# A change to a kernel

A Trainium2 kernel in raw Bass. Each change is traced through the code before it is run; then its result is given, and at the end why.

## The inputs

From the reference program:

~~~python
D_MODEL = 1024
BATCH = 1
SEQ = 256
DEPTH = 2
HEAD_DIM = 64
ATTN_Q_HEADS = 8
ATTN_KV_HEADS = 2
ATTN_GROUP = ATTN_Q_HEADS // ATTN_KV_HEADS
ATTN_WIDTH = ATTN_Q_HEADS * HEAD_DIM
ATTN_KV_WIDTH = ATTN_KV_HEADS * HEAD_DIM
WINDOW = 128
ATTN_BLOCK = 128
RWKV_HEADS = 8
RWKV_WIDTH = RWKV_HEADS * HEAD_DIM
DECAY_LORA = 64
ICLR_LORA = 64
GATE_LORA = 128
RWKV_SIZES = (RWKV_WIDTH, RWKV_WIDTH, RWKV_WIDTH, DECAY_LORA, ICLR_LORA, GATE_LORA)
RWKV_COLS = sum(RWKV_SIZES)
RWKV_LN_EPS = 64e-5
RET_HEADS = 8
RET_WIDTH = RET_HEADS * HEAD_DIM
RET_CHUNK = 128
ROPE_BASE = 10000.0
N_BRANCH = 3
IN_SIZES = (ATTN_WIDTH, ATTN_KV_WIDTH, ATTN_KV_WIDTH, RWKV_COLS,
            RET_WIDTH, RET_WIDTH, RET_WIDTH, RET_WIDTH, N_BRANCH * D_MODEL)
IN_WIDTH = sum(IN_SIZES)
D_FF = -((-8 * D_MODEL) // (3 * 256)) * 256
NORM_EPS = 1e-6
DEPTH_2 = 1
MIX_WIDTH = D_MODEL
MLSTM_WIDTH = MIX_WIDTH // 2
MLSTM_HEADS = 4
MLSTM_HEAD_DIM = MLSTM_WIDTH // MLSTM_HEADS
MLSTM_CHUNK = 128
def setup_inputs(seed=0):
    out = dict(first_inputs(seed))
    for name, value in second_inputs(seed + 1).items():
        if name != "x":
            out[name + "_2"] = value
    return out
def setup_inputs(seed=0):
    import zlib
    import numpy as np
    out = dict(_drawn_inputs(seed))
    spreads = {}
    factors = {'attn_q_norm_g': 8.0,
     'attn_k_norm_g': 8.0,
     'attn_sinks': 29.424,
     'rwkv_w2': 8.0,
     'rwkv_k_k': 7.343,
     'rwkv_k_a': 4.51,
     'rwkv_lnx_g': 4.644,
     'rwkv_lnx_b': 4.991,
     'b_ada_2': 2.696,
     'g_mix_2': 5.49,
     'conv_qk_b_2': 34.292,
     'mlstm_norm_g_2': 8.0,
     'conv_hy_b_2': 3.012,
     'hy_freq_2': 5.851,
     'hyena_norm_g_2': 8.0,
     'g_ffn_2': 5.645,
     'g_final_2': 8.007}
    for name, (base, spread) in spreads.items():
        noise = np.random.default_rng([zlib.crc32(name.encode()), seed]).standard_normal(out[name].shape)
        drawn = base * np.exp(spread * noise) if base else spread * noise
        out[name] = jnp.asarray(drawn.astype(out[name].dtype))
    for name, factor in factors.items():
        out[name] = (out[name] * factor).astype(out[name].dtype)
    return out
~~~

## The kernel

This version passes the check below. Parts that the changes do not touch are left out, as marked.

~~~python
import math
from contextlib import ExitStack
import numpy as np
import concourse.bass as bass
import concourse.mybir as mybir
from concourse.alu_op_type import AluOpType as ALU
F32 = mybir.dt.float32
U32 = mybir.dt.uint32
F32R = mybir.dt.float32r
ACT = mybir.ActivationFunctionType
AX = mybir.AxisListType.X
P = 128
T = 256
TT = T // P
# ... lines 15 to 18 left out
HEADS = 8
# ... lines 20 to 29 left out
B_AK, B_AV, B_R, B_K, B_V, B_LORA, B_GD, B_AQ, B_RQ, B_RK, B_RV, B_RG, B_GATE = (
    0, 1, 2, 6, 10, 14, 15, 16, 20, 24, 28, 32, 36)
RW_BLOCKS = 14
H2, DH2 = 4, 128
EXPERTS, CAP, F_E = 16, 32, 2048
# ... lines 35 to 67 left out
BLOCK = 1 << BASE_LEVEL
# ... lines 69 to 75 left out
    before = sum(2 if m in TILED else 1 for m in SPLIT if m < n)
# ... lines 77 to 79 left out
C_ID, C_ONES, C_BD, C_PERM, C_DUP, C_COS, C_SIN = 0, 128, 256, 384, 512, 768, 1024
C_LVL = 1280
C_GRAM = C_LVL + (LEVELS - BASE_LEVEL) * P
C_CAUSAL = C_GRAM + 512
C_BAND = C_CAUSAL + P
# ... lines 85 to 90 left out
D_CS, D_CI, D_MASK, D_Z, D_SEL, D_IOTA, D_TOK, D_NT = 0, 1024, 2048, 3072, 3328, 3840, 4096, 4098
# ... lines 92 to 117 left out
        at = C_LVL + (n - BASE_LEVEL) * P
# ... lines 119 to 166 left out
def pack_second(a):
    rows = lambda v: np.concatenate([v, np.zeros((P - v.shape[0],) + v.shape[1:], v.dtype)], axis=0)
    b = a["b_in_2"][0]
    bias = np.concatenate([b[:2048], b[2064:]])
# ... lines 171 to 176 left out
def build(nc, io):
    ctx = ExitStack()
    with ctx:
# ... lines 180 to 196 left out
        small = sb("small", [P, 64])
        tri = sb("tri", [P, 2 * TT * HEADS * P])
        solve_tmp = sb("solve_tmp", [P, 144])
# ... lines 200 to 203 left out
        bias = sb("bias", [P, 4])
        PS = ctx.enter_context(nc.psum_tensor("PS", [P, 8, 512], F32))
        def w_(at, *dims):
            n = 1
            for d in dims:
                n *= d
            v = work[:, at:at + n]
            if len(dims) == 2:
                v = v.rearrange("p (a b) -> p a b", b=dims[1])
            if len(dims) == 3:
                v = v.rearrange("p (a b c) -> p a b c", b=dims[1], c=dims[2])
            if len(dims) == 4:
                v = v.rearrange("p (a b c d) -> p a b c d", b=dims[1], c=dims[2], d=dims[3])
            return v
# ... lines 218 to 229 left out
        ident, ones, bd = con[:, C_ID:C_ID + P], con[:, C_ONES:C_ONES + P], con[:, C_BD:C_BD + P]
        perm = con[:, C_PERM:C_PERM + P]
        epsc, lnxc, onec = bias[:, 0:1], bias[:, 1:2], bias[:, 2:3]
        X1, X2, X3 = (w_(n * 1024, HB, T) for n in range(3))
        W1S = w_(2048, HEADS, P)
        LM, Q1 = (tri[:, n * TT * HEADS * P:(n + 1) * TT * HEADS * P].rearrange("p (u s) -> p u s", s=P) for n in range(2))
        Q0 = w_(0, TT * HEADS, P)
        LP = proj[:, B_K:B_K + 4, :].rearrange("p a b -> p (a b)").rearrange("p (c i) -> p c i", i=BLOCK)
        XB = proj[:, B_LORA:B_LORA + 2, :].rearrange("p a b -> p (a b)").rearrange("p (i c) -> p i c", c=BLOCK // 2)
        KK, AT = w_(3072, HB, T), w_(4096, HB, T)
        AR = w_(5120, HB, TT, 2, P)
        GT, Y = w_(7168, HB, T), w_(8192, HB, T)
        GM = w_(9216, HEADS, 3 * P)
        SHIFT = w_(0, RW_BLOCKS, T)
        VTOK, BKT = w_(13312, TT, 512), w_(14336, 2, 512)
        RHS, U, ST = w_(2048, HEADS, HD), w_(2560, HEADS, HD), w_(15872, HB, 2, HD)
        MID, SC, MIDE = small[:, 0:8].rearrange("p (a b) -> p a b", b=TT), small[:, 8:12], small[:, 12:16]
        MX, MM, SK, SUM = small[:, 16:24], small[:, 24:32], small[:, 32:40], small[:, 40:48]
        ATS, SCO, PT = w_(0, 5, T), w_(9216, 1024), w_(10240, HEADS, P)
        KDUP, VATT = w_(1280, 2, T), w_(1792, TT, P)
        DEC, SM = tri[:, 0:HEADS * 3 * P].rearrange("p (h s) -> p h s", s=3 * P), w_(3072, HEADS, 3 * P)
        ROT = w_(12288, HB, T)
        GATED = w_(6144, HB, T)
        VRET, XR = w_(14336, TT, 512), w_(14336, HB, T)
        SQ, STD, RSTD = w_(5120, KD, T), w_(0, T), w_(256, T)
# ... lines 255 to 286 left out
        mod_rows = w_(15360, 512)
# ... lines 288 to 309 left out
        layer_sems = range(z_ready.num, oc_ready.num + 1)
        assert sorted(s.num for s in L.values()) == list(layer_sems)
# ... lines 312 to 322 left out
        def hrow(h):
            return slice(HD * (h % 2), HD * (h % 2) + HD)
        def matrix(t, h):
            return HEADS * t + HEADS // 2 * (h % 2) + h // 2
        c2 = w_(12288, D_WORK)
        c3 = cond.rearrange("p k n -> p (k n)")[:, 0:D_N - D_WORK]
        p2 = w_(16384, P2_N)
# ... lines 330 to 333 left out
        MASK2 = c2[:, D_MASK:D_MASK + 1024]
        FILT, KF = w_(0, TT, 4, 512), w_(4096, TT, 2, 2, 512)
        HYW3, DELTA = w_(8192, 2048), w_(10240, 2048)
        YF = w_(10240, TT, 2, 512)
        TMP = w_(8192, 4, 512)
        WIN = proj[:, 56:60, :].rearrange("p a b -> p (a b)").rearrange("p (a b) -> p a b", b=512)
        ZTOK = WIN
# ... lines 341 to 353 stand in the diff
        XS = proj[:, 8:24, :].rearrange("p e (k s) -> p e k s", s=CAP)
        XSE = proj[:, 24, :].rearrange("p (k s) -> p k s", s=CAP)
        PICK = rounded("pick", "proj", 25 * T, [TT, 512])
        GE = proj[:, 29, :]
        flat = lambda a: proj[:, a:a + 2, :].rearrange("p a b -> p (a b)")
        HSE, HE, HTE, YE = flat(32), flat(34), flat(36), flat(38)
# ... lines 360 to 368 left out
        E2F = w_(0, 4, T)
        G_STAT = stat[:, 0:4 * TT]
        more_slots = w_(0, 4, SLOT)
# ... lines 372 to 381 left out
            return tri[:, 0:SLOT] if at == RING else more_slots[:, at - RING - 1, :]
        def place_full(m):
            return place_sems[PLACES[turn(m) % RING_E]]
        def expert_full(pair, m):
            return PLACE_BASE[PLACES[turn(m) % RING_E]] + 16 * (PAIR * EXPERT_SLOTS // RING_E * pair + turn(m) // RING_E + 1)
        def first_slot(m):
# ... lines 388 to 394 stand in the diff
            moe_sum vec2 out_done place6 place7 h2_scaled z_conv ye_last""".split()
        again = list(L.values())
# ... lines 397 to 403 stand in the diff
         moe_sum, vec2, out_done, place6, place7, h2_scaled, z_conv, ye_last) = (S[n] for n in names2)
        BASE2 = START + LAYERS * LAYER_BLOCKS
        FULL2 = 32 * LAYERS * LAYER_SLOTS // RING
        place_sems = ring_full + [place6, place7]
        PLACE_BASE = [FULL2 + 32 * 5, FULL2 + 32 * 3, FULL2 + 32 * 4] + [0] * (RING_E - RING)
        def out_place(n):
# ... lines 410 to 414 left out
        def second_sync(sp, load, by_rows):
# ... lines 416 to 480 left out
            for n, last in enumerate(OUT_ENDS):
                k = slice(OUT_ENDS[n - 1] + 1 if n else 0, last + 1)
# ... lines 483 to 487 left out
        def second_tensor(pe):
            nt = nc.tensor
            def token_sums(bank, x, lo=0, hi=2, last=2):
                for t in range(TT):
                    for k in range(lo, hi):
                        mm = nt.matmul(PS[:, bank + t, 0:1], x[:, k, P * t:P * (t + 1)], ones[:, 0:1], start=(k == 0), stop=(k == last - 1))
                return mm
            def token_rows(bank):
                for t in range(TT):
                    mm = nt.transpose(PS[:, bank, T + P * t:T + P * (t + 1)], N_STAT[:, t:t + 1].broadcast_to([P, P]), ident)
                mm.then_inc(ss2, 1)
            def four_columns(bank, src, signal):
                for b in range(4):
                    for t in range(TT):
                        c = TT * b + t
                        mm = nt.matmul(PS[:, bank, c:c + 1], src[:, b, P * t:P * (t + 1)], ones[:, 0:1], start=True, stop=True)
                mm.then_inc(signal, 1)
            def four_rows(bank, n):
                pe.wait_ge(r_rs, n)
                for b in range(4):
                    for t in range(TT):
                        c, at = TT * b + t, T * (b % 2) + P * t
                        mm = nt.transpose(PS[:, bank + b // 2, at:at + P], G_STAT[:, c:c + 1].broadcast_to([P, P]), ident)
                mm.then_inc(r_wide, 1)
            def product(q, weight, moving, kn, n_blocks=2, m=P, scaled=None):
                if q >= 2:
                    if q - 2 < 16:
                        pe.wait_ge(act2, q - 1)
# ... lines 516 to 563 left out
            def mlstm():
                pe.wait_ge(act2, 8)
                pe.wait_ge(kf_out, 6)
                for t in range(TT):
                    for b in range(H2):
                        mm = nt.transpose(PS[:, 4 + t, P * b:P * (b + 1)], proj[:, 8 + b, P * t:P * (t + 1)], ident)
                mm.then_inc(m_tr, 1)
# ... lines 571 to 604 stand in the diff
                n = q - 16
                for k in range(lo, hi):
                    at = 2048 * (n % 2) + 256 * k + P * b
                    mm = nt.matmul(PS[:, OUT_BANK[n], T * b:T * (b + 1)], ring[:, out_place(n), at:at + P], hT[:, k, :],
                                   start=(k == 0), stop=(k == KD - 1))
# ... lines 610 to 625 stand in the diff
                            mm = nt.matmul(PS[:, 2 + 2 * kt + s, :], CS[:, t, s, P * kt:P * (kt + 1)], ZTOK[:, t, :], start=(t == 0), stop=(t == 1))
                        return mm
                    for kt in range(TT):
                        if kt == 1:
                            pe.wait_ge(cat_ready if o else m_h, 1 if o else H2)
                        spectrum(kt, 0)
                        spectrum(kt, 1).then_inc(u2_ready, 1)
# ... lines 633 to 652 left out
                for k in range(KD):
                    nt.matmul(PS[:, 5, 0:EXPERTS], mod[:, 24 + k:25 + k].broadcast_to([P, P]), wrt[:, k, :], start=(k == 0), stop=(k == KD - 1))
                for odd in range(2):
                    for half in range(2):
                        c = EXPERTS + 4 * odd
                        nt.matmul(PS[64 * half:64 * half + 64, 5, c:c + 4], ident[:, odd::2], mod[:, 24 + half:32:2], start=True, stop=True)
                pe.wait_ge(r_sq, 2)
                four_columns(2, E2F, r_ss)
            def out():
# ... lines 662 to 664 left out
                pe.wait_ge(act2, 16)
# ... lines 666 to 683 left out
            def route():
# ... lines 685 to 691 left out
                def turned_tokens(lo, hi):
                    for i in range(lo, hi):
                        t, g = i // 2, i % 2
                        for b in range(4):
                            mm = nt.transpose(PS[:, 4 + i, P * b:P * (b + 1)], TOKENS[:, 4 * g + b, P * t:P * (t + 1)], ident)
# ... lines 697 to 699 left out
                for t in range(TT):
                    mm = nt.transpose(PS[0:EXPERTS, 3, P * t:P * (t + 1)], LOG[:, t, :], ident)
# ... lines 702 to 707 left out
                nt.matmul(PS[:, 3, :], ones[0:EXPERTS, :], DIAG[0:EXPERTS, :], start=True, stop=True).then_inc(row_ready, 1)
                pe.wait_ge(topk_done, 2)
                for a in range(2):
                    mm = nt.matmul(PS[:, 2, EXPERTS * a:EXPERTS * (a + 1)], REP[:, a, :, :].rearrange("p a b -> p (a b)"),
                                   ident[0:EXPERTS, 0:EXPERTS], start=True, stop=True)
# ... lines 713 to 733 left out
            def turned(e):
                pe.wait_ge(he_ready, e + 1)
                for c in range(4):
                    mm = nt.transpose(PS[:, 4, P * c:P * (c + 1)], HE[:, c::4], ident)
# ... lines 738 to 760 left out
            def scatter(lo, hi):
                for b in range(lo, hi):
                    src = (YE, YE2)[b // 4]
# ... lines 764 to 837 left out
        def second_scalar(act):
            na = nc.scalar
            def root(n):
                act.wait_ge(ss2, (1, 3, 4)[n - 1])
                at = (2, 6, 2)[n - 1]
                na.activation(N_STAT, PS[:, at:at + TT, 0], ACT.Sqrt, bias=epsc, scale=1.0 / D).then_inc(std2, 1)
            def shifted():
                for k in range(KD):
                    act.wait_ge(h2_scaled, k + 1)
                    na.activation(hT[:, k, :], hT[:, k, :], ACT.Identity, bias=mod[:, k:k + 1]).then_inc(h2_ready, 1)
            def four_roots(n):
                act.wait_ge(r_ss, n)
                na.activation(G_STAT, PS[:, 2, 0:4 * TT], ACT.Sqrt, bias=epsc, scale=1.0 / P).then_inc(r_std, 1)
# ... lines 851 to 853 left out
            def proj_out(lo, hi):
                for q in range(lo, hi):
                    act.wait_ge(block_done, BASE2 + q + 1)
                    at = IN2_BLOCKS[q // 2]
                    for b in range(2):
                        if at is None:
                            n = 2 * (q % 2) + b
                            ins = na.activation(G4[0:H2, n, :], PS[0:H2, q % 2, T * b:T * (b + 1)], ACT.Identity,
                                                bias=p2[0:H2, P2_BG + n:P2_BG + n + 1])
                        else:
                            n = at + 2 * (q % 2) + b
                            ins = na.activation(proj[:, n, :], PS[:, q % 2, T * b:T * (b + 1)], ACT.Sigmoid if at == 12 else ACT.Identity,
                                                bias=p2[:, P2_BIN + n:P2_BIN + n + 1])
                    ins.then_inc(act2, 1)
            def filter_windows(lo, hi):
                for i in range(lo, hi):
# ... lines 870 to 872 left out
                    na.activation(WIN[:, i % 2, :], DELTA[:, 512 * c:512 * (c + 1)], ACT.Exp, scale=c3[:, D_NT - D_WORK + t:D_NT - D_WORK + t + 1]).then_inc(f_win, 1)
            def filter_spectra(lo, hi):
                for i in range(lo, hi):
                    o, s, kt = i // 4, i // 2 % 2, i % 2
                    act.wait_ge(kf_ready, i + 1)
                    na.activation(KF[:, kt, o, s, :], PS[:, 4 + i % 4, :], ACT.Copy).then_inc(kf_out, 1)
# ... lines 879 to 892 left out
            na.activation(LF[0:H2], LF[0:H2], ACT.Exp, scale=-1.0).then_inc(ln_rows, 1)
            act.wait_ge(ln_rows, 1)
            na.activation(LF[0:H2], LF[0:H2], ACT.Ln, bias=onec[0:H2, :]).then_inc(ln_rows, 1)
# ... lines 896 to 898 left out
            proj_out(7, 8)
            filter_spectra(4, 8)
            act.wait_ge(m_tr, 1)
            for t in range(TT):
                na.activation(VT2[:, t, :], PS[:, 4 + t, :], ACT.Copy).then_inc(m_out, 1)
            act.wait_ge(rows_ready, 2)
# ... lines 905 to 916 stand in the diff
                    act.wait_ge(z_tr, 2 * o + t + 1)
                    na.activation(ZTOK[:, t, :], PS[:, 6 + t if o else (7, 0)[t], :], ACT.Copy).then_inc(z_out, 1)
                if o == 0:
                    act.wait_ge(m_h, H2)
                    na.activation(E2F, HS2, ACT.Square).then_inc(r_sq, 1)
                    four_roots(1)
            four_roots(2)
            na.activation(LOG_SHIFT, PS[:, 5, 0:EXPERTS], ACT.Copy)
            na.activation(TOKEN_SHIFT, PS[:, 5, EXPERTS:EXPERTS + KD], ACT.Copy)
# ... lines 926 to 929 left out
            na.activation(bias[:, 3:4], onec, ACT.Exp)
            act.wait_ge(rt_max, 1)
            na.activation(LOG, LOG, ACT.Exp).then_inc(rt_exp, 1)
# ... lines 933 to 937 left out
            na.activation(IG.rearrange("p a b -> p (a b)"), PS[:, 2, 0:32], ACT.Copy).then_inc(ix_out, 1)
            for k in range(KD):
                act.wait_ge(xs_psum, k + 1)
                na.activation(XS[:, :, k, :], banks(4 + k % 4, 1, EXPERTS, CAP), ACT.Identity, bias=TOKEN_SHIFT[:, 4 * (k % 2) + k // 2:4 * (k % 2) + k // 2 + 1]).then_inc(xs_out, 1)
            with act.Fori(0, EXPERTS) as e:
# ... lines 943 to 945 left out
                na.activation(HTE, PS[:, 4, :], ACT.Copy).then_inc(ht_out, 1)
            na.activation(bias[:, 3:4], onec, ACT.Sqrt)
            for n in range(4):
                x = slice(2 * n, 2 * n + 2)
                act.wait_ge(moe_sum, n + 1)
                na.activation(SQ2[:, x, :], xT[:, x, :], ACT.Square).then_inc(sq2, 1)
                if n == 0:
                    act.wait_ge(expert_slots, EXPERT_SLOTS * (EXPERTS + 1))
                    na.activation(YE2, PS[:, 4, :], ACT.Copy).then_inc(ye_last, 1)
            root(3)
        def second_vector(dve):
            nv = nc.vector
            count = [0]
            def link(ins):
                count[0] += 1
                ins.then_inc(vec2, 1)
                dve.wait_ge(vec2, count[0])
            def add_squares(sq, n):
                x = slice(2 * n, 2 * n + 2)
# ... lines 965 to 971 left out
            def token_roots(n):
                dve.wait_ge(std2, n)
                return nv.reciprocal(N_STAT, N_STAT)
# ... lines 975 to 1002 left out
            def conv(dst, src, w, b, lo, hi, blocks):
                tap = lambda i, j: p2[:, w + blocks * j + i:w + blocks * j + i + 1]
                u = lambda i: proj[:, src + i, :]
# ... lines 1006 to 1015 left out
                if src == 0:
# ... lines 1017 to 1019 left out
            def mlstm():
                f = G4[0:H2, 1::2, :]
                i_ = G4[0:H2, 0::2, :]
                lf, bb, aa, nm, emr, zer = (a[0:H2] for a in (LF, BB, AA, NM, EMR, ZER))
                dve.wait_ge(act2, 6)
# ... lines 1025 to 1030 left out
                link(nv.tensor_tensor_scan(bb[:, 0, :], zer[:, 0, :], lf[:, 0, :], 0.0, ALU.add, ALU.add))
                link(nv.tensor_tensor_scan(bb[:, 1, ::-1], zer[:, 0, :], lf[:, 1, ::-1], 0.0, ALU.add, ALU.add))
                link(nv.tensor_tensor(aa, i_, bb, ALU.subtract))
                link(nv.tensor_tensor_scan(nm[:, 0, :], zer[:, 0, :], aa[:, 0, :], NEG, ALU.add, ALU.max))
                nv.tensor_tensor_scan(nm[:, 1, ::-1], zer[:, 0, :], aa[:, 1, ::-1], NEG, ALU.add, ALU.max).then_inc(rows_ready, 1)
                dve.wait_ge(rows_ready, 1)
                link(nv.tensor_tensor(emr, bb, nm, ALU.add))
# ... lines 1038 to 1068 stand in the diff
                dve.wait_ge(r_std, n)
                nv.reciprocal(G_STAT, G_STAT).then_inc(r_rs, 1)
            def group_norm(n, x, gain, at, gate):
                dve.wait_ge(r_wide, n)
                wide = banks((4, 6)[n - 1], 2, 4, T)
                for b in range(4):
                    ins = nv.scalar_tensor_tensor(hT[:, at + b, :], x[:, b, :], p2[:, gain + b:gain + b + 1], wide[:, b, :], ALU.mult, ALU.mult)
# ... lines 1076 to 1080 left out
            def hyena():
                z = HX2[:, 8:12, :]
                dve.wait_ge(m_h, H2)
                for o in range(2):
                    for kt in range(TT):
                        dve.wait_ge(u2_ready, TT * o + kt + 1)
                        x, f = PS[:, 2 + 2 * kt:4 + 2 * kt, :], KF[:, kt, o, :, :]
                        for n, (a, b) in enumerate(((0, 0), (1, 1), (0, 1), (1, 0))):
# ... lines 1089 to 1095 left out
                    for half in range(2):
# ... lines 1097 to 1102 left out
                        nv.tensor_tensor(zh, zh, HX2[:, 4 * o + half:4 * o + 4:2, :], ALU.mult).then_inc(z_ready2, 1)
                        dve.wait_ge(z_ready2, 2 * o + half + 1)
# ... lines 1105 to 1108 left out
                    if o == 0:
                        dve.wait_ge(act2, 16)
# ... lines 1111 to 1119 left out
            def low_tokens(lo, hi):
                for i in range(lo, hi):
                    t, c = i // 2, slice(512 * (i % 2), 512 * (i % 2) + 512)
# ... lines 1123 to 1125 left out
            def route():
                m, s = ST4[:, 0:TT], ST4[:, TT:2 * TT]
                wide = lambda a: a.unsqueeze(2).broadcast_to([P, TT, EXPERTS])
# ... lines 1129 to 1134 left out
                nv.tensor_tensor(LOG, LOG, wide(m), ALU.subtract).then_inc(rt_max, 1)
# ... lines 1136 to 1138 left out
                link(nv.reciprocal(s, s))
                nv.tensor_tensor(LOG, LOG, wide(s), ALU.mult).then_inc(rt_prob, 1)
# ... lines 1141 to 1157 left out
                eye = ident[0:EXPERTS, 0:EXPERTS].unsqueeze(2).broadcast_to([EXPERTS, EXPERTS, CAP])
                nv.tensor_tensor(DIAG[0:EXPERTS, :].rearrange("p (e s) -> p e s", s=CAP), eye,
                                 IDXF.unsqueeze(1).broadcast_to([EXPERTS, EXPERTS, CAP]), ALU.mult).then_inc(diag_ready, 1)
                for a, src in enumerate((IDXF, VAL)):
                    ins = nv.tensor_copy(REP[:, a, :, :], src.unsqueeze(1).broadcast_to([EXPERTS, 4, CAP]))
# ... lines 1163 to 1174 left out
            def experts():
# ... lines 1176 to 1203 left out
                for n, b in enumerate((6, 7, 0, 1)):
# ... lines 1205 to 1229 left out
            for n, last in enumerate(OUT_ENDS):
                k = slice(OUT_ENDS[n - 1] + 1 if n else 0, last + 1)
                wide = PS[:, 4, T:2 * T].unsqueeze(1).broadcast_to([P, k.stop - k.start, T])
                nv.tensor_tensor(hT[:, k, :], hT[:, k, :], wide, ALU.mult).then_inc(h2_ready, 1)
        block = ctx.enter_context(nc.Block())
        @block.sync
        def _(sp):
            def load(slot, pieces):
                for dst, src in pieces:
                    sp.dma_start(dst, src).then_inc(ring_full[slot], 16)
# ... lines 1240 to 1279 left out
        def _(pool):
            pool.memset(bias[:, 0:1], EPS).then_inc(bias_set, 1)
            pool.memset(bias[:, 1:2], LNX_EPS).then_inc(bias_set, 1)
            pool.memset(bias[:, 2:3], 1.0).then_inc(bias_set, 1)
            for l in range(LAYERS):
# ... lines 1285 to 1290 left out
                pool.memset(w_(9216, 2048), 0.0).then_inc(gm_zero, 1)
                pool.wait_ge(block_done, done(l, N_PROJ - 1))
                pool.memset(w_(9216 + 2048, 1024), 0.0).then_inc(gm_zero, 1)
# ... lines 1294 to 1306 left out
        def _(pe):
# ... lines 1308 to 1520 left out
            def rwkv_grams(t):
# ... lines 1522 to 1529 left out
                for h in range(HEADS):
                    bk = 2 + h % 2 + 2 * (h // 2 % 2)
# ... lines 1532 to 1537 left out
            def rwkv_levels(l):
# ... lines 1539 to 1541 left out
                for lev in range(BASE_LEVEL, LEVELS):
                    last = lev == LEVELS - 1
                    for pair in range(0, GROUPS, 2):
# ... lines 1545 to 1552 left out
                        for g in (pair, pair + 1):
# ... lines 1554 to 1557 left out
                            for i in range(4):
                                bk, c = 2 + 2 * (g % 2) + i // 2, 2 * P * (i % 2)
# ... lines 1560 to 1651 left out
            def rwkv_norm_and_retention(l):
                def scores(lo, hi):
                    for i in range(lo, hi):
                        h = SCORE_HEADS[i]
                        o, b, bk = hrow(h), h // 2, 2 + h % 2 + 2 * (h // 2 % 2)
# ... lines 1657 to 1679 left out
                for h in range(HEADS):
# ... lines 1681 to 1683 left out
                    bk, c = 2 + b // 2, T * (b % 2)
# ... lines 1685 to 1694 left out
            def mix(l, br, lo, hi):
                src, at, ready = ((proj, B_AQ, oa_out), (Y, 0, ob_ready), (proj, B_RQ, oc_ready))[br]
# ... lines 1697 to 1787 left out
        def _(act):
# ... lines 1789 to 1798 left out
            def high_weights(l, *slots):
                for n in slots:
# ... lines 1801 to 1806 left out
                    na.activation(high(n)[:, w], ring[:, n % RING, w], ACT.Copy).then_inc(high_ready, 1)
# ... lines 1808 to 1822 left out
            def norm_root(m):
                act.wait_ge(ss_ready, m + 1)
                na.activation(STD, PS[:, 2, 0:T], ACT.Sqrt, bias=epsc, scale=1.0 / D).then_inc(std_ready, 1)
# ... lines 1826 to 1829 left out
            def lora_outputs():
                for n, (dst, col) in enumerate(((X1, PL_W0), (AT, PL_A0))):
                    act.wait_ge(lora_done, n + 1)
                    for b in range(HB):
                        na.activation(dst[:, b, :], PS[:, 2 + 2 * n + b // 2, T * (b % 2):T * (b % 2 + 1)], ACT.Sigmoid,
                                      bias=par[:, col + b:col + b + 1]).then_inc(lora_out, 1)
                act.wait_ge(lora_done, 3)
                for n in range(2):
                    na.activation(GT[:, 2 * n:2 * n + 2, :].rearrange("p a b -> p (a b)"), PS[:, 6 + n, :], ACT.Copy).then_inc(lora_out, 1)
            def rwkv_prep():
# ... lines 1840 to 1842 left out
                for t in range(TT):
                    na.activation(VTOK[:, t, :], PS[:, 4 + t, :], ACT.Copy).then_inc(tok_out, 1)
            def rwkv_exponentials():
                act.wait_ge(cum_ready, 2)
                na.activation(X1[:, :, :], X1[:, :, :], ACT.Exp, scale=-KAPPA).then_inc(exps_ready, 1)
                na.activation(X3[:, :, :], X2[:, :, :], ACT.Exp, scale=-KAPPA).then_inc(exps_ready, 1)
                act.wait_ge(exps_ready, 2)
                na.activation(X2[:, :, :], X2[:, :, :], ACT.Exp, scale=KAPPA).then_inc(exps_ready, 1)
                na.activation(MIDE, MID[:, :, 1], ACT.Exp, scale=-KAPPA).then_inc(exps_ready, 1)
            def rwkv_decayed():
                act.wait_ge(tok_ready, 2)
                for n in range(2):
                    na.activation(BKT[:, n, :], PS[:, 6 + n, :], ACT.Copy).then_inc(tok_out, 1)
            def rwkv_blocks_transposed(t):
                act.wait_ge(tq_ready, t + 1)
                for n in range(2):
                    g = 2 * t + n
                    na.activation(Q0[:, 4 * g:4 * g + 4, :].rearrange("p a b -> p (a b)"), PS[:, 6 + n, :], ACT.Copy).then_inc(q0_ready, 1)
            def rwkv_chunk(t):
# ... lines 1862 to 1864 left out
                for odd in range(2):
                    na.activation(RHS[:, odd::2, :], banks(6 + odd, 1, HB, HD), ACT.Copy).then_inc(rhs_out, 1)
                act.wait_ge(u_ready, t + 1)
                na.activation(U[:, :, :].rearrange("p a b -> p (a b)"), PS[:, 2, :], ACT.Copy).then_inc(u_out, 1)
                act.wait_ge(y_ready, t + 1)
                na.activation(Y[:, :, P * t:P * (t + 1)], banks(3, 1, HB, P), ACT.Copy).then_inc(y_out, 1)
            def rwkv_norm():
                act.wait_ge(vr_ready, 1)
                for t in range(TT):
                    na.activation(VRET[:, t, :], PS[:, t, :], ACT.Copy).then_inc(vr_out, 1)
                act.wait_ge(ln_ss, 2)
                na.activation(LN_STAT, PS[:, 6, 0:4 * HB], ACT.Sqrt, bias=lnxc, scale=1.0 / HD).then_inc(ln_std, 1)
            def attention(l):
                act.wait_ge(att_ss, 1)
                na.activation(ATT_STAT, PS[:, 2, 0:4 * (HB + 1)], ACT.Sqrt, bias=epsc, scale=1.0 / HD).then_inc(att_std, 1)
                act.wait_ge(att_tr, 1)
                na.activation(VATT[:, :, :].rearrange("p a b -> p (a b)"), PS[:, 6, 0:T], ACT.Copy).then_inc(att_kv, 1)
# ... lines 1882 to 1884 left out
                na.activation(KDUP[:, :, :].rearrange("p a b -> p (a b)"), PS[:, 5, :], ACT.Copy).then_inc(att_kv, 1)
                proj_out(l, 21, 22)
                tile_highs(l, 24)
                for r, (t, heads) in enumerate(ROUNDS):
                    act.wait_ge(sc_max, r + 1)
                    na.activation(SCO, SCO, ACT.Exp).then_inc(sc_exp, 1)
                    na.activation(SK[:, 0:len(heads)], SK[:, 0:len(heads)], ACT.Exp).then_inc(sc_exp, 1)
# ... lines 1892 to 1896 left out
                    na.activation(PT[:, :, :].rearrange("p a b -> p (a b)"), banks(6, 2), ACT.Copy).then_inc(pt_out, 1)
# ... lines 1898 to 1900 left out
                    na.activation(proj[:, B_AQ + b0:B_AQ + b1, P * t:P * (t + 1)],
                                  PS[:, 4, P * b0:P * b1].rearrange("p (a b) -> p a b", b=P), ACT.Copy).then_inc(oa_out, 1)
            def retention():
                act.wait_ge(oc_psum, 1)
                na.activation(proj[:, B_RQ:B_RQ + HB, :].rearrange("p a b -> p (a b)"), banks(2, 2), ACT.Copy).then_inc(oc_out, 1)
                act.wait_ge(oc_ss, 1)
                na.activation(OC_STAT, PS[:, 2, 0:4 * HB], ACT.Sqrt, bias=epsc, scale=1.0 / HD).then_inc(oc_std, 1)
# ... lines 1908 to 1928 left out
            for lo, hi in FIRST_COLUMNS:
# ... lines 1930 to 1932 left out
                na.activation(first_columns(high_0, lo, hi), first_columns(ring[:, 0, :], lo, hi), ACT.Copy).then_inc(high_ready, 1)
# ... lines 1934 to 2004 left out
        def _(dve):
            nv = nc.vector
            count = [0]
            def link(ins):
                count[0] += 1
                ins.then_inc(vec_order, 1)
                dve.wait_ge(vec_order, count[0])
# ... lines 2012 to 2048 left out
            def norm_scale(m):
                dve.wait_ge(std_ready, m + 1)
                nv.reciprocal(RSTD, STD).then_inc(rstd_ready, 1)
# ... lines 2052 to 2078 left out
            def rwkv_prep(l):
# ... lines 2080 to 2095 left out
                nv.tensor_tensor(x2c, x2c, mid.unsqueeze(2).broadcast_to([P, 8, P]), ALU.subtract).then_inc(cum_ready, 1)
# ... lines 2097 to 2121 left out
            def rwkv_triangles(t):
                mask = con[:, C_GRAM:C_GRAM + P].bitcast(U32).unsqueeze(1).broadcast_to([P, 4, P])
                dve.wait_ge(lm_zero, 1)
                dve.wait_ge(l_ready, t + 1)
                for n in range(2):
                    nv.copy_predicated(LM[:, HEADS * t + 4 * n:HEADS * t + 4 * n + 4, :], mask, banks(4 + 2 * t + n, 1, 4, P)).then_inc(l_taken, 1)
            def diagonal_blocks(lo, hi):
                dve.wait_ge(l_taken, GROUPS)
                for n in range(lo, hi):
                    c = slice(BLOCK * n, BLOCK * (n + 1))
                    src = LM[c, :, c].rearrange("p u c -> p c u").unsqueeze(2).broadcast_to([BLOCK, BLOCK, 2, TT * HEADS])
# ... lines 2133 to 2153 left out
            def rwkv_grams(t):
# ... lines 2155 to 2158 left out
                mask = con[:, C_GRAM + P:C_GRAM + 4 * P].bitcast(U32)
                for h in range(HEADS):
# ... lines 2161 to 2163 left out
                    nv.copy_predicated(GM[:, h, :], mask, PS[:, 2 + h % 2 + 2 * (h // 2 % 2), 0:3 * P]).then_inc(gram_taken, 1)
# ... lines 2165 to 2212 left out
            def attention(l):
# ... lines 2214 to 2246 left out
                for rnd, (t, heads) in enumerate(ROUNDS):
                    n, w = len(heads), P * (t + 1)
                    s = SCO.rearrange("p (a b) -> p a b", b=w)
                    wide = lambda a: a[:, 0:n].unsqueeze(2).broadcast_to([P, n, w])
                    mask = con[:, C_BAND:C_BAND + w] if t else con[:, C_CAUSAL:C_CAUSAL + P]
# ... lines 2252 to 2268 left out
                    nv.tensor_tensor(s, s, wide(SUM), ALU.mult).then_inc(p_ready, 1)
# ... lines 2270 to 2281 left out
            def rwkv_norm_and_retention(l):
                def scores(lo, hi):
# ... lines 2284 to 2477 left out
~~~

## The check

Each version is built for the chip and then run in the instruction-level simulator with its race detector on. The run must end, and the outputs must be finite and agree with the reference within bounds. A version can fail by a data race, a semaphore race, a deadlock, NaN or inf, wrong values, a read of memory that it has not written, or a refusal by the build. The simulator fills memory that was never written with NaN and refuses most reads of bytes that still belong to an earlier tile. The race detector takes semaphore waits and drains, with what follows from them, as order. Queue order serves between TensorE's matmuls and transposes, except in the row-tile case below; on another engine it does not order a compute instruction's write after an earlier compute instruction's read, whatever the distance. It also counts as data races, when nothing orders them, two engines on one PSUM bank and 32-partition quadrant, reads included; two matmuls from different row tiles of one tiling mode into one bank and quadrant; and two Pool instructions in which different Q7 cores both read or both write the same 16 partitions, the cores being counted from each operand's start partition. A wait on an engine's compute instruction covers its earlier compute instructions. Most reads of SBUF or PSUM bytes last written under another tensor's name are refused, padding included.

## Change 1, to the kernel above

~~~diff
--- before.py
+++ after.py
@@ -341,13 +341,16 @@
         YT_BANK = [6, 0, 7, 1]
         OUT_BANK = [3, 1, 0, 1]
         OUT_ENDS = [3, 5, 7]
-        E2, EMS, NUM = w_(0, 2, TT, T), w_(1024, 2, T), w_(1536, 2, T)
+        E2, SMASK, NUM = w_(0, 2, TT, T), w_(1024, 2, 2, P), w_(1536, 2, T)
+        ON_DIAGONAL, OFF_DIAGONAL = slice(0, 4, 3), slice(1, 7, 5)
         HS2 = w_(2048, H2, T)
         LF, BB = (tri[:, n * 512:(n + 1) * 512].rearrange("p (a b) -> p a b", b=T) for n in range(2))
         VT2 = proj[:, 48:52, :].rearrange("p a b -> p (a b)").rearrange("p (a b) -> p a b", b=512)
         G4 = proj[:, 52:56, :]
         AA, NM, EMR, ZER = (proj[:, b:b + 2, :] for b in (0, 2, 4, 6))
-        ACOL = small[:, 0:16].rearrange("p (d t h) -> p d t h", t=TT, h=H2)
+        COLS = solve_tmp[:, 0:32]
+        ACOL, ECOL = (COLS[:, c:c + 16].rearrange("p (d t h) -> p d t h", t=TT, h=H2) for c in (0, 16))
+        RCOL = solve_tmp[:, 32:36]
         gs1, gs2 = small[:, 16:24], small[:, 24:32]
         QK2, HX2 = proj[:, 28:36, :], proj[:, 36:48, :]
         tok_high, tok_low = rounded("tok_high", "proj", 0, [TT, D]), rounded("tok_low", "proj", 49 * T, [TT, D])
@@ -388,7 +391,7 @@
             return m + 1 if m < EXTRA else m
         names2 = """two_loaded f_hid f_arg f_sin f_abs f_win f_h f_filt f_sum kf_ready kf_out
             sq2 ss2 std2 h2_ready act2 dve2 conv_ready conv_act gate_rows ln_rows rows_ready em_rows
-            m_tr m_out m_s m_em m_emo m_arg m_exp m_w m_num m_h
+            m_tr m_out m_s m_em m_den m_rs m_arg m_exp m_w m_num m_h
             z_tr z_out u2_ready yf_ready yt_ready z_ready2 r_sq r_ss r_std r_rs r_wide cat_ready
             tok2 tok2_out tok2_low rt_logit rt_max rt_exp rt_prob rt_tr topk_done ix_ready ix_out diag_ready row_ready pick_ready xs_psum xs_out
             expert_slots xs_staged ge_ready hs_ready he_ready ht_ready ht_out ye_ready scattered
@@ -397,7 +400,7 @@
         S = {n: again[i - 1] if 0 < i <= len(again) else sem(n) for i, n in enumerate(names2)}
         (two_loaded, f_hid, f_arg, f_sin, f_abs, f_win, f_h, f_filt, f_sum, kf_ready, kf_out,
          sq2, ss2, std2, h2_ready, act2, dve2, conv_ready, conv_act, gate_rows, ln_rows, rows_ready, em_rows,
-         m_tr, m_out, m_s, m_em, m_emo, m_arg, m_exp, m_w, m_num, m_h,
+         m_tr, m_out, m_s, m_em, m_den, m_rs, m_arg, m_exp, m_w, m_num, m_h,
          z_tr, z_out, u2_ready, yf_ready, yt_ready, z_ready2, r_sq, r_ss, r_std, r_rs, r_wide, cat_ready,
          tok2, tok2_out, tok2_low, rt_logit, rt_max, rt_exp, rt_prob, rt_tr, topk_done, ix_ready, ix_out, diag_ready, row_ready, pick_ready, xs_psum, xs_out,
          expert_slots, xs_staged, ge_ready, hs_ready, he_ready, ht_ready, ht_out, ye_ready, scattered,
@@ -571,34 +574,59 @@
                 project(8, 9)
                 pe.wait_ge(m_out, 2)
                 pe.wait_ge(rows_ready, 2)
-                for d in range(2):
-                    for t in range(TT):
-                        at = 4 * (2 * d + t)
-                        mm = nt.transpose(PS[:, 5, at:at + 4], AA[0:H2, d, P * t:P * (t + 1)], ident[0:H2, 0:H2])
+                for n, src in enumerate((AA, EMR)):
+                    if n:
+                        pe.wait_ge(em_rows, 1)
+                    for d in range(2):
+                        for t in range(TT):
+                            at = 16 * n + 4 * (2 * d + t)
+                            mm = nt.transpose(PS[:, 5, at:at + 4], src[0:H2, d, P * t:P * (t + 1)], ident[0:H2, 0:H2])
                 mm.then_inc(m_tr, 1)
-                pe.wait_ge(em_rows, 1)
                 pe.wait_ge(conv_act, 1)
                 pe.wait_ge(kf_out, 8)
                 for h in range(H2):
                     if h:
-                        pe.wait_ge(m_h, h)
+                        pe.wait_ge(m_exp, h)
                     sel = c2[0:H2, D_SEL + P * h:D_SEL + P * (h + 1)]
-                    nt.matmul(PS[:, 3, :], sel, NM[0:H2, :, :].rearrange("p a b -> p (a b)"), start=True, stop=True)
-                    nt.matmul(PS[:, 4, :], sel, EMR[0:H2, :, :].rearrange("p a b -> p (a b)"), start=True, stop=True).then_inc(m_em, 1)
+                    nt.matmul(PS[:, 3, :], sel, NM[0:H2, :, :].rearrange("p a b -> p (a b)"), start=True, stop=True).then_inc(m_em, 1)
                     for j in range(TT):
                         mm = nt.matmul(PS[:, 2, T * j:T * (j + 1)], QK2[:, 4 + h, P * j:P * (j + 1)], QK2[:, h, :], start=True, stop=True)
                     mm.then_inc(m_s, 1)
                     project(9 + 2 * h, 10 + 2 * h)
                     pe.wait_ge(m_w, h + 1)
+                    if h:
+                        pe.wait_ge(m_h, h)
                     for d in range(2):
-                        for j in range(TT):
-                            nt.matmul(PS[:, 5, T * d:T * (d + 1)], VT2[:, j, P * h:P * (h + 1)], E2[:, d, j, :], start=(j == 0), stop=(j == 1))
+                        for t in range(TT):
+                            c, reach = TT * d + t, range(t, TT) if d else range(t + 1)
+                            for j in reach:
+                                mm = nt.matmul(PS[:, 4, c:c + 1], E2[:, d, j, P * t:P * (t + 1)], ones[:, 0:1],
+                                               start=(j == reach[0]), stop=(j == reach[-1]))
+                    mm.then_inc(m_den, 1)
                     for d in range(2):
-                        for j in range(TT):
-                            mm = nt.matmul(PS[:, 6, T * d:T * (d + 1)], ones, E2[:, d, j, :], start=(j == 0), stop=(j == 1))
-                    mm.then_inc(m_num, 1)
+                        far, near = (1, 0) if d else (0, 1)
+                        nt.matmul(PS[:, 5, T * d:T * (d + 1)], VT2[:, far, P * h:P * (h + 1)], E2[:, d, far, :], start=True, stop=False)
+                        mm = nt.matmul(PS[:, 5, T * d + P * near:T * d + P * (near + 1)], VT2[:, near, P * h:P * (h + 1)],
+                                       E2[:, d, near, P * near:P * (near + 1)], start=False, stop=True)
                     if h < H2 - 1:
                         project(10 + 2 * h, 11 + 2 * h)
+                    else:
+                        z_turned(0)
+                    pe.wait_ge(m_rs, h + 1)
+                    for c in range(4):
+                        mm = nt.transpose(PS[:, 6, P * c:P * (c + 1)], RCOL[:, c:c + 1].broadcast_to([P, P]), ident)
+                    mm.then_inc(m_num, 1)
+            def z_turned(o):
+                if o == 0:
+                    pe.wait_ge(z_conv, 1)
+                    pe.wait_ge(act2, 15)
+                for t in range(TT):
+                    for i, b in enumerate((0, 2, 1, 3)):
+                        if o and t == 0 and i % 2 == 0:
+                            pe.wait_ge(z_ready2, i // 2 + 1)
+                        bk = 6 + t if o else (7, 0)[t]
+                        mm = nt.transpose(PS[:, bk, P * b:P * (b + 1)], HX2[:, 8 + b, P * t:P * (t + 1)], ident)
+                    mm.then_inc(z_tr, 1)
             def out_loaded(n):
                 pe.wait_ge(ring_full[out_place(n)], out_full(n))
             def out_part(q, b, lo, hi):
@@ -610,16 +638,8 @@
                 return mm
             def hyena():
                 for o in range(2):
-                    if o == 0:
-                        pe.wait_ge(z_conv, 1)
-                        pe.wait_ge(act2, 15)
-                    for t in range(TT):
-                        for i, b in enumerate((0, 2, 1, 3)):
-                            if o and t == 0 and i % 2 == 0:
-                                pe.wait_ge(z_ready2, i // 2 + 1)
-                            bk = 6 + t if o else (7, 0)[t]
-                            mm = nt.transpose(PS[:, bk, P * b:P * (b + 1)], HX2[:, 8 + b, P * t:P * (t + 1)], ident)
-                        mm.then_inc(z_tr, 1)
+                    if o:
+                        z_turned(1)
                     def spectrum(kt, t):
                         pe.wait_ge(z_out, 2 * o + t + 1)
                         for s in range(2):
@@ -905,12 +925,18 @@
             na.activation(EMR[0:H2], EMR[0:H2], ACT.Exp, scale=-1.0).then_inc(em_rows, 1)
             proj_out(8, 9)
             act.wait_ge(m_tr, 2)
-            na.activation(small[:, 0:16], PS[:, 5, 0:16], ACT.Copy).then_inc(m_out, 1)
+            na.activation(COLS, PS[:, 5, 0:32], ACT.Copy).then_inc(m_out, 1)
+            act.wait_ge(m_out, 3)
             for h in range(H2):
                 act.wait_ge(m_em, h + 1)
-                na.activation(EMS.rearrange("p a b -> p (a b)"), PS[:, 4, :], ACT.Copy).then_inc(m_emo, 1)
+                for d in range(2):
+                    far = slice(P * (1 - d), P * (2 - d))
+                    na.activation(E2[:, d, d, far], PS[:, 3, T * d:T * (d + 1)][:, far], ACT.Exp, bias=ACOL[:, d, d, h:h + 1])
                 act.wait_ge(m_arg, h + 1)
-                na.activation(E2, E2, ACT.Exp).then_inc(m_exp, 1)
+                for d in range(2):
+                    x = E2[:, d, :, :].rearrange("p j t -> p (j t)").rearrange("p (q s) -> p q s", s=P)[:, ON_DIAGONAL, :]
+                    ins = na.activation(x, x, ACT.Exp)
+                ins.then_inc(m_exp, 1)
                 proj_out(9 + 2 * h, min(11 + 2 * h, 16))
             for o in range(2):
                 for t in range(TT):
@@ -1038,31 +1064,39 @@
                 nv.tensor_scalar(nm, nm, -1.0, None, ALU.mult).then_inc(rows_ready, 1)
                 dve.wait_ge(rows_ready, 2)
                 dve.wait_ge(m_out, 3)
-                e1 = E2.rearrange("p d j t -> p (d j t)")
+                e_diagonal, mask = (x.rearrange("p d (q s) -> p d q s", s=P)[:, :, ON_DIAGONAL, :]
+                                    for x in (E2.rearrange("p d j t -> p d (j t)"), MASK2.rearrange("p (d n) -> p d n", d=2)))
+                e_beside = E2.rearrange("p d j t -> p (d j t)").rearrange("p (q s) -> p q s", s=P)[:, OFF_DIAGONAL, :]
+                scores = PS[:, 2, :].rearrange("p (q s) -> p q s", s=P)
+                rcol, wide = RCOL.rearrange("p (d t) -> p d t", t=TT), PS[:, 6, :]
                 for h in range(H2):
                     dve.wait_ge(m_em, h + 1)
                     for d in range(2):
                         for j in range(TT):
-                            ins = nv.tensor_scalar(E2[:, d, j, :], PS[:, 3, T * d:T * (d + 1)], ACOL[:, d, j, h:h + 1], 0.0, ALU.add, ALU.min)
+                            near = slice(P * j, P * (j + 1))
+                            ins = nv.tensor_scalar(E2[:, d, j, near], PS[:, 3, T * d:T * (d + 1)][:, near], ACOL[:, d, j, h:h + 1], 0.0, ALU.add, ALU.min)
                     ins.then_inc(m_arg, 1)
+                    dve.wait_ge(m_s, h + 1)
+                    for d in range(2):
+                        ins = nv.scalar_tensor_tensor(SMASK[:, d, :, :], scores[:, ON_DIAGONAL, :], DH2 ** -0.5, mask[:, d, :, :], ALU.mult, ALU.mult)
+                    link(ins)
                     dve.wait_ge(m_exp, h + 1)
-                    link(nv.tensor_tensor(e1, e1, MASK2, ALU.mult))
-                    dve.wait_ge(m_s, h + 1)
-                    e3 = E2.rearrange("p d j t -> p d (j t)")
-                    nv.scalar_tensor_tensor(e3, PS[:, 2, :].unsqueeze(1).broadcast_to([P, 2, 512]), DH2 ** -0.5, e3, ALU.mult, ALU.mult)\
-                        .then_inc(m_w, 1)
+                    for d in range(2):
+                        nv.tensor_tensor(e_diagonal[:, d, :, :], e_diagonal[:, d, :, :], SMASK[:, d, :, :], ALU.mult)
+                    nv.scalar_tensor_tensor(e_beside, scores[:, 1:3, :], DH2 ** -0.5, e_beside, ALU.mult, ALU.mult).then_inc(m_w, 1)
                     lo, hi = max(4 * h - 2, 0), min(4 * h + 2, 12)
                     dve.wait_ge(act2, 8 + hi // 2)
                     conv(HX2, 16, P2_CHW, P2_CHB, lo, hi, 12)
                     if h == H2 - 1:
                         dve.sem_inc(z_conv, 1)
+                    dve.wait_ge(m_den, h + 1)
+                    den = PS[:, 4, 0:4].rearrange("p (d t) -> p d t", t=TT)
+                    link(nv.scalar_tensor_tensor(rcol, den, -1.0, ECOL[:, :, :, h], ALU.mult, ALU.max))
+                    link(nv.tensor_tensor(rcol, den, rcol, ALU.max))
+                    nv.reciprocal(rcol, rcol).then_inc(m_rs, 1)
                     dve.wait_ge(m_num, h + 1)
-                    dve.wait_ge(m_emo, h + 1)
-                    ems = EMS.rearrange("p a b -> p (a b)")
                     num = NUM.rearrange("p a b -> p (a b)")
-                    link(nv.scalar_tensor_tensor(num, PS[:, 6, :], -1.0, ems, ALU.mult, ALU.max))
-                    link(nv.tensor_tensor(num, PS[:, 6, :], num, ALU.max))
-                    link(nv.reciprocal(num, num))
+                    link(nv.tensor_copy(num, wide))
                     link(nv.tensor_tensor(num, PS[:, 5, :], num, ALU.mult))
                     nv.tensor_tensor(HS2[:, h, :], NUM[:, 0, :], NUM[:, 1, :], ALU.add).then_inc(m_h, 1)
             def group_roots(n):
~~~

### Trace

1. Hunks in order.
- Layout: `EMS` gives way to `SMASK = w_(1024, 2, 2, P)`, work columns 1024 to 1535; new slices pick blocks (0, 3) and (1, 6). `ACOL` moves from `small` to `solve_tmp[:, 0:16]`; `ECOL` is columns 16 to 31, `RCOL` 32 to 35.
- Names: `m_emo` becomes `m_den, m_rs`, one name more, so later names shift one place in `again`.
- TensorE `mlstm`: `EMR` transposed into bank 5; loop head waits on `m_exp` in place of `m_h`; denominators go to bank 4 columns 0 to 3; numerators take two matmuls per direction; `RCOL` transposed into bank 6; `z_turned(0)` moves into h = 3.
- TensorE `hyena`: calls only `z_turned(1)`.
- ScalarE: copies 32 columns to `COLS`; reads bank 3 for the far blocks; Exp on the diagonal blocks.
- VectorE: near blocks only, `SMASK` from bank 2, reciprocal on `rcol`, copy of bank 6.

2. Semaphore shift. `again[i - 1] if 0 < i <= len(again) else sem(n)` gives each name its own semaphore either way. The size of `L` and its clearing are left out.

3. `COLS`. Bank 5 columns 0 to 31 are written by eight transposes, `at = 16 * n + 4 * (2 * d + t)` = 0, 4, ..., 28. The `EMR` ones follow `pe.wait_ge(em_rows, 1)`. `m_tr` reaches 2 on the last; MATMULs complete in program order, as the Trainium skill's "TensorE: Matmul & The Clock Gate" states. ScalarE copies after `act.wait_ge(m_tr, 2)` and waits `m_out >= 3` on itself before using `ACOL` as bias; VectorE waits on the same value. `solve_tmp` has 144 columns, 36 are used, all written under that name first. Closed.

4. Blocks of `E2`. The flat block index is 4d + 2j + token block. ScalarE writes `E2[:, d, d, far]`: d = 0 gives block 1, d = 1 gives block 6, equal to `OFF_DIAGONAL`. VectorE writes blocks 0, 3, 4, 7. Blocks 2 and 5 stay unwritten. Are they read? Denominators: d = 0, t = 0 reads j = 0; t = 1 reads j = 0, 1 (blocks 1, 3); d = 1, t = 0 reads blocks 4, 6; t = 1 reads block 7. Numerators read `E2[:, 0, 0, :]` (0, 1), block 3, `E2[:, 1, 1, :]` (6, 7), block 4. Neither 2 nor 5 appears. `scores[:, 1:3, :]` is (j = 0, tokens 128 up) and (j = 1, tokens below 128), matching blocks 1 and 6.

5. Bank 3, h = 0. TensorE writes it: `nt.matmul(PS[:, 3, :], sel, NM...).then_inc(m_em, 1)`. ScalarE does `act.wait_ge(m_em, h + 1)` and then reads `PS[:, 3, T * d:T * (d + 1)][:, far]`: columns 128 to 255, then 256 to 383, all 128 partitions. VectorE does `dve.wait_ge(m_em, h + 1)` and then reads `PS[:, 3, ...][:, near]`: columns 0 to 127, 128 to 255, 256 to 383, 384 to 511, all 128 partitions. Does anything order the two readers? ScalarE's `act.wait_ge(m_arg, h + 1)` stands after its two bank 3 reads, so those do not follow VectorE's. VectorE's last wait on ScalarE before its reads is `m_out >= 3`, raised by the `COLS` copy, which precedes ScalarE's bank 3 reads; its wait on `m_exp` comes after `ins.then_inc(m_arg, 1)`. Through TensorE: `m_em` = 1 is raised before either read. Both engines are released by one increment. In the passing version ScalarE read bank 4 at this point, so the pairing is new. The Trainium skill's "PSUM — Partial Sum Buffer" says two engines on one bank and quadrant collide, read against read and at disjoint columns included, and the check counts this as a data race. The two reads share bank 3 on all four quadrants with no order.

6. The same pair on later trips. For h = 1, VectorE has waited `m_exp >= 1`, which covers only ScalarE's h = 0 work; ScalarE has waited `m_arg >= 1`, covering only VectorE's h = 0 reads. Both are released by `m_em` = 2. For h = 3 likewise at `m_em` = 4. The conflict repeats four times.

7. Rewrite of banks 3 and 2 for h = 1. `pe.wait_ge(m_exp, 1)` covers ScalarE's earlier reads and, through `m_arg`, VectorE's reads of bank 3. Bank 2's last reader is the `e_beside` instruction raising `m_w`, which TensorE awaited at h = 0. The dropped `m_h` wait returns before banks 4 and 5 are written: `pe.wait_ge(m_h, h)`. Ordered.

8. Rewrite of `E2` for h = 1. Its TensorE readers of h = 0 precede the matmul raising `m_em` = 2, so both writers come later. `SMASK` is rewritten after `m_s` = 2, which follows TensorE's wait on `m_w` = 1, covering the earlier `tensor_tensor` reads. The `link(ins)` orders the `SMASK` write before its read.

9. Accumulation. Bank 4: each column's group closes before the next `start=True`, c = 0, 1, 2, 3. Bank 5: for d = 0 `start=True` writes columns 0 to 255 and the second matmul adds on 128 to 255; then d = 1 opens on 256 to 511 and adds on 256 to 383. No two groups are open together. At h = 0 the bank 5 write follows `m_w` = 1, hence VectorE's wait on `m_out >= 3`, so the `COLS` copy has finished. Earlier readers of bank 4 (`VT2` copy, `filter_spectra`) lie behind `m_out >= 2` and `kf_out >= 8`.

10. Denominator chain. `m_den` = h + 1 releases VectorE; each instruction has one PSUM input, `den`, shape [128, 2, 2], like `ECOL[:, :, :, h]`. `m_rs` releases the four transposes into bank 6, and `m_num` on the last covers the bank 5 matmuls. `RCOL` is rewritten after VectorE's wait on `m_num` of the trip before. Column c = 2d + t lands at 128c, the layout of bank 5, so the product lines up.

11. `z_turned(0)` at h = 3. It waits `z_conv >= 1` and `act2 >= 15`. `project(15, 16)` has been issued; ScalarE at h = 2 runs `proj_out(13, 15)`, giving `act2` = 15. VectorE at h = 3 has hi = 12, waits `act2 >= 14`, runs `conv`, raises `z_conv` before waiting on `m_den`, already issued. No cycle. Bank 0 was last read for q = 14, covered by `act2 >= 15`; bank 7 by `kf_out >= 8`. `dve.sem_inc(z_conv, 1)` is a bare increment; the end of `conv` is left out, so its completion order is not traced.

12. Weighing. Steps 3, 4 and 7 to 11 close or rest on unprinted lines met later. The bank 3 pair of step 5 is unordered on every schedule and is met at h = 0, ahead of anything in step 11 and of any value comparison. The version should stop on a data race: ScalarE and VectorE both reading PSUM bank 3 after `m_em` = 1.

Verdict before the run: it fails with a data race (chance of passing: 4 in 100).

### Result

The version failed with a data race.

~~~text
PsumBankConflict: PSUM bank conflict (core 0): Activation READ(PS) and the earlier DVE READ(PS) both use PSUM bank 3, partitions 0-31, and nothing orders them: the earlier instruction is DVE instruction #966 and engine Activation is only synchronized with DVE instructions through #962.
Prior Instruction I-13515 : DVE TensorScalarPtr out=[dt.float32@work_set+896:[[16640, 128], [1, 128]]] in=[dt.float32@PS_set+1920:[[4096, 128], [1, 128]], dt.float32@solve_tmp_set+12:[[144, 128], [1, 1]], 0] op0=AluOpType.add reverse0=False op1=AluOpType.min reverse1=False apply_transpose=False is_tensor_scalar_addr=False is_scalar_tensor_tensor=False is_tensor_tensor_scan=False negate_second_output=False  update:S[qt_ready]++1
Current Instruction I-11556 : ACT Activation wait:S[q1_ready]>=1 out=[dt.float32@work_set+128:[[16640, 128], [1, 128]]] in=[dt.float32@PS_set+1664:[[4096, 128], [1, 128]], dt.float32@solve_tmp_set:[[144, 128], [1, 1]], 1, 0] func=ActivationFunctionType.Exp 
~~~

## Trying a fix

Step 5 found it. DVE #966 reads `PS_set+1920` (bank 3, column 384, `m_arg`'s instruction); Activation reads `PS_set+1664` (column 128), knowing DVE only through #962. A repair must order the readers: raising ScalarE's existing `m_arg` wait does so, without a new semaphore.

~~~diff
--- before.py
+++ after.py
@@ -930,8 +930,8 @@
             for h in range(H2):
                 act.wait_ge(m_em, h + 1)
+                act.wait_ge(m_arg, h + 1)
                 for d in range(2):
                     far = slice(P * (1 - d), P * (2 - d))
                     na.activation(E2[:, d, d, far], PS[:, 3, T * d:T * (d + 1)][:, far], ACT.Exp, bias=ACOL[:, d, d, h:h + 1])
-                act.wait_ge(m_arg, h + 1)
                 for d in range(2):
                     x = E2[:, d, :, :].rearrange("p j t -> p (j t)").rearrange("p (q s) -> p q s", s=P)[:, ON_DIAGONAL, :]
~~~

`m_arg` rises on VectorE's last bank 3 read of each trip, so ScalarE's reads follow all four. The next trip's bank 3 write waits for `m_exp`, which covers both readers. VectorE needs only `m_em` to raise `m_arg`, so no cycle arises, and no count changes. Hidden risks remain in the partial-width accumulation in bank 5 and in the end of `conv`, whose lines are left out. A pass is likely. Chance of passing: 86 in 100.

The patched version passed the check.

The run confirms that the earlier `m_arg` wait cures the fault; the patched version was not run on a chip. Given up is the overlap of ScalarE's far-block Exp with VectorE's bank 3 reads. The forecast's "needs only `m_em`" is false: `dve.wait_ge(m_out, 3)` precedes the loop, and later trips also follow `m_exp`, `m_den` and `m_num`. None of these waits for the moved reads of its own trip, so no cycle follows. The sentence that a repair "must order the readers" is too strong: a copy of the rows in another PSUM bank for ScalarE would also keep the two readers apart.

## Why change 1 failed

The deciding rule is in the Trainium skill's "PSUM — Partial Sum Buffer": two engines collide on one bank and quadrant, even as two readers at disjoint columns. Before the change ScalarE read bank 4 here and VectorE alone read bank 3. The page reports error 1004 and wrong read data, so a run of the failing version on a chip would be expected to go wrong where the reads overlap in time (not run).

The trace in hindsight. Step 5 decided it, with the right bank, semaphore and trip. Steps 2 and 11 rested on left-out lines (the size and clearing of `L`, the end of `conv`), and each says so. The failing run stopped at h = 0 and settles neither; the patched version leaves the semaphore names and `z_turned(0)` alone and passed the check, which settles nothing about the chip. Step 6's repeats at h = 1 to 3 are the same fault (not run), and the moved wait orders them too, since it stands inside the loop. Step 10 is wrong in one detail: the first two instructions after `m_den` take `den` from PSUM, but `nv.reciprocal(rcol, rcol)` has no PSUM input; nothing turns on it. The trace named no second fault, and the passing run showed none.

To carry over. When part of a PSUM evacuation moves to a second engine, list the readers of each bank and quadrant, and check that waits or drains, directly or through a third engine, order the two readers. A shared wait on the producing matmul orders each reader after the write, not the readers against each other, even at disjoint columns.
